# Reordered block products in the output projection and first FF1 block of a Strassen-Winograd matmul, with the fourth product given its own PSUM accumulator

A Trainium2 kernel in Tile, reviewed for correctness before it was run.

## The reference

~~~python
import math
import jax, jax.numpy as jnp
from jax import lax
import numpy as np
D_MODEL = 1024
BATCH = 1
SEQ = 1024
DEPTH = 1
A_HEADS = 4
A_HEAD_DIM = 64
A_WIDTH = A_HEADS * A_HEAD_DIM
IDX_HEADS = 4
IDX_DIM = 64
TOPK_MAX = 256
B_GROUPS = 4
B_WIDTH = 256
B_GROUP_DIM = B_WIDTH // B_GROUPS
CHUNK = 128
C_HEADS = 4
C_HEAD_DIM = 32
C_V_DIM = 2 * C_HEAD_DIM
C_WIDTH = C_HEADS * C_V_DIM
N_BRANCH = 3
D_FF = 4 * D_MODEL
Q_BLOCK = 128
EPS = 1e-6
NEG = -1e30
IN_SIZES = (
    A_WIDTH, A_WIDTH, A_WIDTH,
    IDX_HEADS * IDX_DIM, IDX_DIM, IDX_HEADS,
    2 * B_WIDTH,
    C_HEADS * 2 * C_HEAD_DIM,
    C_HEADS * 2 * C_HEAD_DIM,
    C_WIDTH,
    N_BRANCH * D_MODEL,
)
N_IN = sum(IN_SIZES)
kernel_name = "hybrid_dsa_gmlp_diffattn_gated"
def rms_norm(x, g):
    xf = x.astype(jnp.float32)
    y = xf * lax.rsqrt(jnp.mean(xf * xf, axis=-1, keepdims=True) + EPS)
    return (y * g.astype(jnp.float32)).astype(x.dtype)
def layer_norm(x, g, b):
    xf = x.astype(jnp.float32)
    mu = jnp.mean(xf, axis=-1, keepdims=True)
    xc = xf - mu
    y = xc * lax.rsqrt(jnp.mean(xc * xc, axis=-1, keepdims=True) + EPS)
    return (y * g.astype(jnp.float32) + b.astype(jnp.float32)).astype(x.dtype)
def split_cols(t):
    offs = np.cumsum(np.array(IN_SIZES))[:-1].tolist()
    return jnp.split(t, offs, axis=-1)
def dsa_attention(q, k, v, q_idx, k_idx, w_idx):
    bsz, seq = q.shape[0], q.shape[1]
    n_keys = seq
    top_k = min(TOPK_MAX, n_keys // 4)
    key_pos = jnp.arange(n_keys)
    idx_scale = IDX_DIM ** -0.5
    w_scale = IDX_HEADS ** -0.5
    attn_scale = A_HEAD_DIM ** -0.5
    def block(i):
        t0 = i * Q_BLOCK
        qb = lax.dynamic_slice_in_dim(q, t0, Q_BLOCK, axis=1)
        qib = lax.dynamic_slice_in_dim(q_idx, t0, Q_BLOCK, axis=1)
        wb = lax.dynamic_slice_in_dim(w_idx, t0, Q_BLOCK, axis=1)
        q_pos = t0 + jnp.arange(Q_BLOCK)
        causal = key_pos[None, :] <= q_pos[:, None]
        dots = jnp.einsum('bqhd,bsd->bqhs', qib, k_idx).astype(jnp.float32) * idx_scale
        score = jnp.einsum('bqh,bqhs->bqs', wb.astype(jnp.float32) * w_scale, jax.nn.relu(dots))
        score = jnp.where(causal[None], score, -jnp.inf)
        _, sel = lax.top_k(score, top_k)
        valid = sel <= q_pos[None, :, None]
        kg = jax.vmap(lambda kb, ib: kb[ib])(k, sel)
        vg = jax.vmap(lambda vb, ib: vb[ib])(v, sel)
        logits = jnp.einsum('bqhd,bqkhd->bqhk', qb, kg).astype(jnp.float32) * attn_scale
        logits = jnp.where(valid[:, :, None, :], logits, NEG)
        p = jax.nn.softmax(logits, axis=-1).astype(v.dtype)
        return jnp.einsum('bqhk,bqkhd->bqhd', p, vg)
    out = lax.map(block, jnp.arange(seq // Q_BLOCK))
    return out.transpose(1, 0, 2, 3, 4).reshape(bsz, seq, A_WIDTH)
def chunked_sgu(u, v, ln_g, ln_b, w_s, b_s):
    bsz, seq = u.shape[0], u.shape[1]
    vn = layer_norm(v, ln_g, ln_b)
    vc = vn.reshape(bsz, seq // CHUNK, CHUNK, B_GROUPS, B_GROUP_DIM)
    w_causal = w_s * jnp.tril(jnp.ones((CHUNK, CHUNK), w_s.dtype))
    s = jnp.einsum('gts,bcsgd->bctgd', w_causal, vc) + b_s.T[None, None, :, :, None]
    return u * s.reshape(bsz, seq, B_WIDTH)
def diff_attention(q, k, v, lam, lambda_init, subln_g):
    bsz, seq = q.shape[0], q.shape[1]
    key_pos = jnp.arange(seq)
    scale = C_HEAD_DIM ** -0.5
    def block(i):
        t0 = i * Q_BLOCK
        qb = lax.dynamic_slice_in_dim(q, t0, Q_BLOCK, axis=1)
        q_pos = t0 + jnp.arange(Q_BLOCK)
        causal = key_pos[None, :] <= q_pos[:, None]
        logits = jnp.einsum('bqhcd,bshcd->bhcqs', qb, k).astype(jnp.float32) * scale
        logits = jnp.where(causal[None, None, None], logits, NEG)
        p = jax.nn.softmax(logits, axis=-1)
        a = p[:, :, 0] - lam * p[:, :, 1]
        return jnp.einsum('bhqs,bshe->bqhe', a.astype(v.dtype), v)
    out = lax.map(block, jnp.arange(seq // Q_BLOCK))
    out = out.transpose(1, 0, 2, 3, 4).reshape(bsz, seq, C_HEADS, C_V_DIM)
    out = rms_norm(out, subln_g) * (1.0 - lambda_init)
    return out.reshape(bsz, seq, C_WIDTH)
def setup_inputs(seed: int = 0) -> dict:
    key = jax.random.key(seed)
    ks = jax.random.split(key, 20)
    f32 = jnp.float32
    def nrm(k, shape, scale):
        return jax.random.normal(k, shape, f32) * scale
    def gain(k, shape):
        return 1.0 + 0.01 * jax.random.normal(k, shape, f32)
    return {
        "x": nrm(ks[0], (BATCH, SEQ, D_MODEL), 1.0),
        "attn_norm_g": gain(ks[1], (DEPTH, D_MODEL)),
        "w_in": nrm(ks[2], (DEPTH, D_MODEL, N_IN), D_MODEL ** -0.5),
        "idx_k_norm_g": gain(ks[3], (DEPTH, IDX_DIM)),
        "idx_k_norm_b": nrm(ks[4], (DEPTH, IDX_DIM), 0.01),
        "sgu_norm_g": gain(ks[5], (DEPTH, B_WIDTH)),
        "sgu_norm_b": nrm(ks[6], (DEPTH, B_WIDTH), 0.01),
        "sgu_w_s": nrm(ks[7], (DEPTH, B_GROUPS, CHUNK, CHUNK), CHUNK ** -0.5),
        "sgu_b_s": gain(ks[8], (DEPTH, B_GROUPS, CHUNK)),
        "diff_lambda": nrm(ks[9], (DEPTH, 4, C_HEAD_DIM), 0.1),
        "diff_subln_g": gain(ks[10], (DEPTH, C_V_DIM)),
        "w_branch_a": nrm(ks[11], (DEPTH, A_WIDTH, D_MODEL), A_WIDTH ** -0.5),
        "w_branch_b": nrm(ks[12], (DEPTH, B_WIDTH, D_MODEL), B_WIDTH ** -0.5),
        "w_branch_c": nrm(ks[13], (DEPTH, C_WIDTH, D_MODEL), C_WIDTH ** -0.5),
        "w_out": nrm(ks[14], (DEPTH, D_MODEL, D_MODEL), D_MODEL ** -0.5),
        "mlp_norm_g": gain(ks[15], (DEPTH, D_MODEL)),
        "w_ff1": nrm(ks[16], (DEPTH, D_MODEL, D_FF), D_MODEL ** -0.5),
        "w_ff2": nrm(ks[17], (DEPTH, D_FF, D_MODEL), D_FF ** -0.5),
        "final_norm_g": gain(ks[18], (D_MODEL,)),
    }
def reference(x, attn_norm_g, w_in, idx_k_norm_g, idx_k_norm_b, sgu_norm_g, sgu_norm_b,
              sgu_w_s, sgu_b_s, diff_lambda, diff_subln_g, w_branch_a, w_branch_b,
              w_branch_c, w_out, mlp_norm_g, w_ff1, w_ff2, final_norm_g):
    bsz, seq = x.shape[0], x.shape[1]
    for l in range(DEPTH):
        lambda_init = 0.8 - 0.6 * math.exp(-0.3 * l)
        h = rms_norm(x, attn_norm_g[l])
        proj = h @ w_in[l]
        (a_q, a_k, a_v, i_q, i_k, i_w, b_uv, c_q, c_k, c_v, gates) = split_cols(proj)
        y_a = dsa_attention(
            a_q.reshape(bsz, seq, A_HEADS, A_HEAD_DIM),
            a_k.reshape(bsz, seq, A_HEADS, A_HEAD_DIM),
            a_v.reshape(bsz, seq, A_HEADS, A_HEAD_DIM),
            i_q.reshape(bsz, seq, IDX_HEADS, IDX_DIM),
            layer_norm(i_k, idx_k_norm_g[l], idx_k_norm_b[l]),
            i_w)
        b_act = jax.nn.gelu(b_uv)
        u, v = jnp.split(b_act, 2, axis=-1)
        y_b = chunked_sgu(u, v, sgu_norm_g[l], sgu_norm_b[l], sgu_w_s[l], sgu_b_s[l])
        lq = diff_lambda[l].astype(jnp.float32)
        lam = jnp.exp(jnp.sum(lq[0] * lq[1])) - jnp.exp(jnp.sum(lq[2] * lq[3])) + lambda_init
        y_c = diff_attention(
            c_q.reshape(bsz, seq, C_HEADS, 2, C_HEAD_DIM),
            c_k.reshape(bsz, seq, C_HEADS, 2, C_HEAD_DIM),
            c_v.reshape(bsz, seq, C_HEADS, C_V_DIM),
            lam, lambda_init, diff_subln_g[l])
        g = jax.nn.sigmoid(gates).reshape(bsz, seq, N_BRANCH, D_MODEL)
        merged = (g[:, :, 0] * (y_a @ w_branch_a[l])
                  + g[:, :, 1] * (y_b @ w_branch_b[l])
                  + g[:, :, 2] * (y_c @ w_branch_c[l]))
        x = x + merged @ w_out[l]
        h2 = rms_norm(x, mlp_norm_g[l])
        x = x + jnp.square(jax.nn.relu(h2 @ w_ff1[l])) @ w_ff2[l]
    return rms_norm(x, final_norm_g)
_first_inputs = setup_inputs
def setup_inputs(seed=0):
    import zlib
    import numpy as np
    out = dict(_first_inputs(seed))
    spreads = {}
    factors = {'attn_norm_g': 5.123,
     'idx_k_norm_g': 8.0,
     'idx_k_norm_b': 8.0,
     'sgu_norm_g': 8.0,
     'sgu_norm_b': 8.0,
     'sgu_b_s': 8.0,
     'diff_lambda': 6.073,
     'diff_subln_g': 8.0,
     'mlp_norm_g': 6.857,
     'final_norm_g': 5.853}
    for name, (base, spread) in spreads.items():
        noise = np.random.default_rng([zlib.crc32(name.encode()), seed]).standard_normal(out[name].shape)
        drawn = base * np.exp(spread * noise) if base else spread * noise
        out[name] = __import__('jax').numpy.asarray(drawn.astype(out[name].dtype))
    for name, factor in factors.items():
        out[name] = (out[name] * factor).astype(out[name].dtype)
    return out
_narrow_inputs = setup_inputs
def setup_inputs(seed=0):
    out = dict(_narrow_inputs(seed))
    wider = {'idx_k_norm_g': 3.59,
     'idx_k_norm_b': 4.7,
     'sgu_norm_g': 10.08,
     'sgu_norm_b': 9.67,
     'sgu_b_s': 7.92,
     'diff_subln_g': 12.0,
     'mlp_norm_g': 5.99,
     'final_norm_g': 6.6}
    for name, times in wider.items():
        mean = out[name].mean()
        out[name] = (mean + times * (out[name] - mean)).astype(out[name].dtype)
    return out
_drawn_inputs = setup_inputs
def setup_inputs(seed=0):
    import zlib
    import numpy as np
    out = dict(_drawn_inputs(seed))
    spreads = {}
    factors = {}
    for name, (base, spread) in spreads.items():
        noise = np.random.default_rng([zlib.crc32(name.encode()), seed]).standard_normal(out[name].shape)
        drawn = base * np.exp(spread * noise) if base else spread * noise
        out[name] = __import__('jax').numpy.asarray(drawn.astype(out[name].dtype))
    for name, factor in factors.items():
        out[name] = (out[name] * factor).astype(out[name].dtype)
    return out
~~~

## The kernel before

This version passed the check below.

Parts that the change does not touch are left out, as marked.

~~~python
import math
from contextlib import ExitStack, nullcontext
import concourse.bass as bass
import concourse.tile as tile
from concourse import mybir
from concourse.masks import make_identity
F32 = mybir.dt.float32
F32R = mybir.dt.float32r
BF16 = mybir.dt.bfloat16
F16 = mybir.dt.float16
I32 = mybir.dt.int32
AF = mybir.ActivationFunctionType
ALU = mybir.AluOpType
P = 128
S = 1024
D = 1024
NT = S // P
KC = D // P
D_FF = 4096
TOPK = 256
EPS = 1e-6
NEG = -1e30
LAM_INIT = 0.8 - 0.6 * math.exp(0.0)
INT_MIN = -(2 ** 31)
INT_MAX = 2 ** 31 - 1
GELU_C = math.sqrt(2.0 / math.pi)
O_AQ, O_AK, O_AV, O_IQ, O_IK, O_B, O_CQ, O_CK, O_CV, O_G = (
    0, 256, 512, 768, 1024, 1092, 1604, 1860, 2116, 2372)
IKW = 68
def trunk_kernel(tc, x, attn_g, w_in, ikg, ikb, sgug, sgub, sguw, sgubs, dlam, dsub,
# ... lines 31 to 35 left out
    with ExitStack() as top:
        cst = top.enter_context(tc.tile_pool(name="cst", bufs=1, reuse_waits="tile"))
        bigctx = top.enter_context(ExitStack())
        wp = bigctx.enter_context(tc.tile_pool(name="wp", bufs=1, reuse_waits="tile", side="right"))
        big = bigctx.enter_context(tc.tile_pool(name="big", bufs=4, reuse_waits="tile", side="right"))
        dram = top.enter_context(tc.tile_pool(name="dram", bufs=1, space=bass.MemoryType.DRAM))
# ... lines 42 to 44 left out
        def small(shape, name, bufs=4, dtype=F32):
            return spool[0].tile(shape, dtype, name=name, tag=name, bufs=bufs)
        def hi(t):
            return t.bitcast(F32)
        def load_slab(pool, src, k0, c0, kc, nb, bufs):
# ... lines 50 to 52 left out
            raw = pool.tile(shape, F32, name="wr", tag="wr" + sz, bufs=br)
            dma(raw, src[k0:k0 + kc * P, c0:c0 + nb].rearrange("(k p) n -> p k n", p=P))
            if bh:
                H = pool.tile(shape, F32R, name="wh", tag="wh" + sz, bufs=bh)
                L = pool.tile(shape, F32R, name="wl", tag="wl" + sz, bufs=bl)
            else:
                HL = pool.tile([P, 2, kc, nb], F32R, name="whl", tag="whl" + sz, bufs=bl)
                H, L = HL[:, 0], HL[:, 1]
# ... lines 61 to 74 left out
        ident = cst.tile([P, P], F32, name="ident")
        make_identity(nc, ident)
        nhalf = cst.tile([P, 8], F32, name="nhalf")
# ... lines 78 to 89 left out
        def to_T(hn, i, TH, TL, tpool):
            half, c = divmod(i, 4)
            for cg in range(2):
                tp = tpool.tile([P, 4, P], F32, name="tp", tag="tp")
# ... lines 94 to 99 left out
        def big_pair(name):
            Hs = [big.tile([P, 8, 512], F32R, name=name + "H", tag="big") for _ in range(2)]
            Ls = [big.tile([P, 8, 512], F32R, name=name + "L", tag="big") for _ in range(2)]
            return Hs, Ls
        t_g = {z: [dram.tile([P, S], F32, name="t_%s%d" % (z, j)) for j in range(8)] for z in "abc"}
        y_s = {z: [[dram.tile([P, S], F32, name="y_%s%d%d" % (z, l, c)) for c in range(2)] for l in range(2)]
               for z in "abc"}
        wo_s = {n: [dram.tile([2 * P, 512], F32, name="wo_s%d_%d" % (n, kk)) for kk in range(2)] for n in (4, 5, 6, 7)}
        hH, hL = big_pair("h")
        with ExitStack() as ph:
            p1 = ph.enter_context(tc.tile_pool(name="p1", bufs=1, reuse_waits="tile"))
            spool[0] = p1
            pss = ph.enter_context(tc.tile_pool(name="pss", bufs=3, space=bass.MemoryType.PSUM))
            pst = ph.enter_context(tc.tile_pool(name="pst", bufs=2, space=bass.MemoryType.PSUM))
            pso = ph.enter_context(tc.tile_pool(name="pso", bufs=1, space=bass.MemoryType.PSUM))
            psm = ph.enter_context(tc.tile_pool(name="psm", bufs=2, space=bass.MemoryType.PSUM))
            def stk(name, dtype=F32R):
                return p1.tile([P, S], dtype, name=name, tag="stk", bufs=6)
            NE = 4
            def ebuf(name, dtype=F32):
                return p1.tile([P, S], dtype, name=name, tag="E", bufs=NE)
            def eu(name, dtype=F32):
                return p1.tile([P, 1088], dtype, name=name, tag="Eu", bufs=2)
            def ring(tag, bufs, n, dt=F32):
                def f(name, shape=(P, n), dtype=dt):
                    return p1.tile(list(shape), dtype, name=name, tag=tag, bufs=bufs)
# ... lines 126 to 133 left out
            YW = 2176
            def ybuf(name, dtype=F32R):
                return p1.tile([P, YW], dtype, name=name, tag="y", bufs=2)
            def mmps():
                return psm.tile([P, 512], F32, name="mm", tag="mm")
            def spsum():
                return pss.tile([P, 512], F32, name="S", tag="S")
# ... lines 141 to 146 left out
            wps = pso.tile([P, 512], F32, name="O", tag="O")
            for _ in range(12):
                nc.tensor.matmul(wps, warm[:, 0:P], warm, start=True, stop=True)
            AHEAD = 2
            xts, normed = [], []
            g_bc = stk("g_bc", F32)
            for i in range(NT):
# ... lines 154 to 156 left out
                if i == 0:
# ... lines 158 to 163 left out
                    for s in range(2):
                        raw = wp.tile([P, 4, 256], F32, name="wr", tag="wr1024", bufs=W1[0])
# ... lines 166 to 189 left out
            def tr_chunks(half, w, lo=0):
                H, L = w
                return [(H[:, k, :], L[:, k, :], hH[half][:, k, lo:512], hL[half][:, k, lo:512])
                        for k in range(KC)]
            vscr = {"c": dram.tile([4, P, 8, P], F32, name="cvs"), "a": dram.tile([4, P, 8, P], F32, name="avs")}
# ... lines 195 to 202 left out
            wh_sc = p1.tile([P, NT, 4], F32, name="wh_sc")
            mv = p1.tile([P, NT, 2], F32, name="ikmv")
# ... lines 205 to 214 left out
            cm = p1.tile([P, 2 * S], BF16, name="cm")
# ... lines 216 to 222 left out
            sg_bc = p1.tile([P, 256], F32, name="sg_bc")
            sb_bc = p1.tile([P, 256], F32, name="sb_bc")
            dma(sg_bc, sgug[0].partition_broadcast(P))
            dma(sb_bc, sgub[0].partition_broadcast(P))
            subg = p1.tile([P, 1], F32, name="subg")
# ... lines 228 to 232 left out
            neglam = p1.tile([P, 1], F32, name="neglam")
# ... lines 234 to 237 left out
            wT = p1.tile([P, 4, P], F32, name="wsT")
            tp = pst.tile([P, 4, P], F32, name="tp", tag="tp")
# ... lines 240 to 244 left out
            bsT = p1.tile([P, 4], F32, name="bsT")
            tp = pst.tile([P, 4, P], F32, name="tp", tag="tp")
# ... lines 247 to 258 left out
            for g in range(2):
                tp = pst.tile([P, 4, P], F32, name="tp", tag="tp")
# ... lines 261 to 268 left out
            def new_scr(name):
                return [[dram.tile([P, S], F32, name="%s%d%d" % (name, j, l)) for l in range(2)] for j in range(2)]
            def proj_T(c0, scr, lo0=0, gate=None):
                for jt in range(2):
                    w_ = load_st(c0 + jt * P)
                    for half in range(2):
# ... lines 275 to 278 left out
                        H = st2("stH", (P, 512), F32R)
                        L = st2("stL", (P, 512), F32R)
# ... lines 281 to 292 left out
            QT = list(range(2, NT))
# ... lines 294 to 300 left out
            def index_head(h):
                j, r = divmod(h, 2)
                Q = stk("iQ")
# ... lines 304 to 328 left out
            M = {}
            NQ = len(QT)
            ON_ACT = (7, 6)
            thr = p1.tile([P, NQ], F32, name="selthr")
# ... lines 333 to 340 left out
            def selection():
                for a, i in enumerate(QT):
                    nc.vector.memset(thr[:, a:a + 1], float(P * (i + 1) - TOPK * (2 if i in ON_ACT else 1)))
                K = small([P, NQ], "selK", 1, I32)
# ... lines 345 to 413 left out
            def pv_pair(Pt, j, V, finish):
                O = pso.tile([P, 256], F32, name="O", tag="O")
                last = 2 * j + 1
                for m_ in range(j + 1):
                    blocks = [(kt, q) for kt in (2 * m_, 2 * m_ + 1) for q in range(2) if kt <= 2 * j + q]
                    w = len(blocks) * P
                    tp = pst.tile([P, 4, P], F32, name="tp", tag="tp")
# ... lines 421 to 429 left out
                    H = pt("ptH")
                    L = pt("ptL")
# ... lines 432 to 442 left out
            def softmax_tile(logits, n, mask, scale, name):
                E = ebuf(name)
# ... lines 445 to 458 left out
            def c_attention():
                o_s = [dram.tile([P, 4, 256], F32, name="o_s%d" % g) for g in range(2)]
                scale = 32.0 ** -0.5
                for h in range(4):
# ... lines 463 to 472 left out
                    V = stk("cV")
                    dma(hi(V), vscr["c"][h].rearrange("p k e -> p (k e)"))
                    for j in range(4):
# ... lines 476 to 500 left out
                        def finish(O, lo, j=j, h=h, r1s=r1s):
                            oT = oa("oT", (64, 256))
                            nc.vector.tensor_tensor(oT, O[0:64, :], lo, op=ALU.add)
                            tp = pst.tile([P, 4, P], F32, name="tp", tag="tp")
# ... lines 505 to 512 left out
                for g in range(2):
                    tps = [pst.tile([P, 4, P], F32, name="tp", tag="tp") for _ in range(2)]
# ... lines 515 to 539 left out
            def sgu():
# ... lines 541 to 548 left out
                vn_s = [dram.tile([P, 4, 256], F32, name="vn_s%d" % g) for g in range(2)]
# ... lines 550 to 609 left out
            EARLY = 4
# ... lines 611 to 659 left out
            def a_attention():
                scale = 64.0 ** -0.5
                for h in range(4):
# ... lines 663 to 671 left out
                    V = stk("aV")
# ... lines 673 to 749 left out
            for kk in range(2):
                B = {}
# ... lines 752 to 770 left out
            for raw in raws:
                H, L = [ebuf(nm, F32R).rearrange("p (k n) -> p k n", k=2) for nm in ("waH", "waL")]
# ... lines 773 to 777 left out
            for half in range(2):
                mH[half], mL[half] = [big.tile([P, 8, 512], F32R, name=nm, tag="big") for nm in ("mH", "mL")]
            more = [stk("ta", F32) for _ in range(2)]
            for j in range(8):
                for half in range(2):
                    hs = slice(half * 512, half * 512 + 512)
                    if (2 * j + half) % 3 == 2:
                        t, acc = [more[(2 * j + half) // 3 % 2][:, c * 512:c * 512 + 512] for c in range(2)]
                    else:
                        t, acc = st2("tg"), pt("acc", dtype=F32)
                    dma(t, t_g["a"][j][:, hs])
# ... lines 789 to 794 left out
        FF_PAIRS = D_FF // (2 * P)
        GROUPS = (4, 4, 4, 4)
        a_s = {n: [dram.tile([P, G, 512], F32, name="a_s%d_%d" % (n, g)) for g, G in enumerate(GROUPS)]
               for n in range(1, 8)}
        pair_at = [(g, i) for g, G in enumerate(GROUPS) for i in range(G)]
        x3_s = [dram.tile([P, D], F32, name="x3_s%d" % i) for i in range(NT)]
        with ExitStack() as ph:
            pC0 = ph.enter_context(tc.tile_pool(name="pC0", bufs=1, reuse_waits="tile"))
            def room(n, name, shape=(P, 2, 4, 512), dtype=F32R):
                return (pC0 if n < 3 else pC).tile(list(shape), dtype, name=name, tag="HS%d" % n)
            ptctx = ph.enter_context(ExitStack())
            pT = ptctx.enter_context(tc.tile_pool(name="pT", bufs=1, reuse_waits="tile"))
            def t8(name):
                return pT.tile([P, 4, 512], F32, name=name, tag="t8", bufs=4)
            def w1_cols(t, kh, e):
                for j in range(2):
                    c0 = (2 * j + e) * P
# ... lines 812 to 814 left out
            psm = ptctx.enter_context(tc.tile_pool(name="psm2", bufs=4, reuse_waits="tile", space=bass.MemoryType.PSUM))
            def mmps(tag, shape=(P, 512)):
                return psm.tile(list(shape), F32, name=tag, tag=tag)
            pA = ptctx.enter_context(tc.tile_pool(name="pA", bufs=1, reuse_waits="tile"))
            def weight_split(src, i, eng):
                W = pA.tile([P, 2, 4, 2, P], F32R, name="WS", tag="WS%d" % (i % 3))
                nc.scalar.copy(W[:, 0], src)
                eng.tensor_tensor(W[:, 1], src, hi(W[:, 0]), op=ALU.subtract)
                return W[:, 0], W[:, 1]
            def sum_tile(name):
                return pA.tile([P, 4, 2, P], F32, name=name, tag=name)
            x3 = []
            for i in range(3):
                two = pA.tile([P, 2, D], F32, name="x3", tag="WS%d" % i)
                x3 += [two[:, 0], two[:, 1]]
            x3 += [pA.tile([P, D], F32, name="x3", tag=tag) for tag in ("T1", "T2")]
            with ExitStack() as pw:
                p2 = pw.enter_context(tc.tile_pool(name="p2", bufs=1, reuse_waits="tile"))
                spool[0] = p2
                gm = p2.tile([P, D], F32, name="gm")
                for i in range(NT):
                    dma(x3[i], x[i * P:(i + 1) * P, :])
                dma(gm, mlp_g[0].partition_broadcast(P))
                def token_tile(i, hn):
                    half, c = divmod(i, 4)
                    cs = slice(c * P, (c + 1) * P)
                    for cg in range(2):
                        tp = mmps("x", (P, 4, P))
                        for k in range(4):
                            nc.tensor.transpose(tp[:, k, :], hn[:, (4 * cg + k) * P:(4 * cg + k + 1) * P], ident)
                        if half == 0:
                            dH, dL = HS[cg + 1][:, 0, :, cs], HS[cg + 1][:, 1, :, cs]
                            nc.scalar.copy(dH, tp)
                            nc.vector.tensor_tensor(dL, tp, hi(dH), op=ALU.subtract)
                            if cg == 0:
                                nc.gpsimd.tensor_tensor(A11[:, :, cs], hi(dH), hi(dL), op=ALU.add)
                        elif cg == 0:
                            nc.scalar.copy(A21[:, :, cs], tp)
                        else:
                            nc.scalar.copy(A22[:, :, cs], tp)
                            nc.vector.tensor_tensor(S1[:, :, cs], A21[:, :, cs], tp, op=ALU.add)
                def block_product(n, W, j, ps):
                    prs = split_pairs([(W[0][:, k, j, :], W[1][:, k, j, :], HS[n][:, 0, k, :], HS[n][:, 1, k, :])
                                       for k in range(4)])
                    for m_, (s_, mv_) in enumerate(prs):
                        nc.tensor.matmul(ps, s_, mv_, start=(n in (1, 5, 2) and m_ == 0), stop=(m_ == len(prs) - 1),
                                         skip_group_check=True)
                ORDER0 = (1, 2, 6, 5, 3, 7, 4)
                X = {n: (mH[half][:, k0:k0 + 4], mL[half][:, k0:k0 + 4])
                     for n, half, k0 in ((1, 0, 0), (2, 0, 4), (4, 1, 4))}
                a21, s1, a11, a12 = t8("a21"), t8("s1"), t8("a11"), t8("a12")
                def whole(dst, half, k0):
                    for a in (0, 2):
                        ks = slice(k0 + a, k0 + a + 2)
                        nc.vector.tensor_tensor(dst[:, a:a + 2], hi(mH[half][:, ks]), hi(mL[half][:, ks]), op=ALU.add)
                def comb(dst, x_, y_, op):
                    for a in (0, 2):
                        nc.vector.tensor_tensor(dst[:, a:a + 2], x_[:, a:a + 2], y_[:, a:a + 2], op=op)
                def parts(n, tile_, src):
                    for a in (0, 2):
                        s_ = slice(a, a + 2)
                        nc.scalar.copy(tile_[:, 0, s_], src[:, s_])
                        nc.vector.tensor_tensor(tile_[:, 1, s_], src[:, s_], hi(tile_[:, 0, s_]), op=ALU.subtract)
                    X[n] = tile_[:, 0], tile_[:, 1]
                def token_sums():
                    whole(a21, 1, 0), whole(s1, 1, 4), comb(s1, a21, s1, ALU.add)
                    whole(a11, 0, 0), comb(a21, a11, a21, ALU.subtract), comb(a11, s1, a11, ALU.subtract)
                    parts(6, room(1, "S2w"), a11)
                    parts(5, room(2, "S1w"), s1)
                    yield
                    whole(a12, 0, 4), comb(a12, a12, a11, ALU.subtract)
                    yield
                    parts(3, big.tile([P, 2, 4, 512], F32R, name="S4w", tag="big"), a12)
                    parts(7, big.tile([P, 2, 4, 512], F32R, name="S3w", tag="big"), a21)
                    yield
                def wo_slab(n, kk):
                    if n in wo_s:
                        return load_slab(wp, wo_s[n][kk], 0, 0, 2, 512, W1)
                    kh, e = {1: (0, 0), 2: (1, 0), 3: (1, 1)}[n]
                    return load_slab(wp, w_out, 512 * kh + 256 * kk, 512 * e, 2, 512, W1)
                pieces = [(n, kk) for n in ORDER0 for kk in range(2)]
                slabs = [wo_slab(*pieces[i]) for i in range(2)]
                sums = token_sums()
                next(sums)
                b0, b2 = [None] * 4, [None] * 4
                HS, hns = {}, []
                for at, (n, kk) in enumerate(pieces):
                    if at + 2 < len(pieces):
                        slabs.append(wo_slab(*pieces[at + 2]))
                    if at in (1, 4):
                        next(sums)
                    if at == 8:
                        HS.update({n_: room(n_, "HS%d" % n_) for n_ in (1, 2)})
                        early = pT.tile([P, 2, 4, 256], F32, name="early", tag="t8", bufs=4)
                        B11, B12 = w1_cols(early[:, 0], 0, 0), w1_cols(early[:, 1], 0, 1)
                        A11, S1, A21, A22 = [t8(nm) for nm in ("A11", "S1", "A21", "A22")]
                    if at == 13:
                        def wr():
                            return wp.tile([P, 4, 256], F32, name="wr", tag="wr1024", bufs=W1[0])
                        B21 = w1_cols(wr(), 1, 0)
                        T1 = wr().rearrange("p k (j n) -> p k j n", j=2)
                        nc.vector.tensor_tensor(T1, B12, B11, op=ALU.subtract)
                        WS = [weight_split(B11, 0, nc.gpsimd), weight_split(B21, 1, nc.gpsimd)]
                    wH, wL = slabs[at]
                    for c in range(4):
                        if kk == 0 and n == 1:
                            b0[c] = mmps("b0")
                        elif kk == 0 and n in (2, 5):
                            b2[c] = mmps("x")
                        ps = b2[c] if n in (2, 5, 3) else b0[c]
                        cs = slice(c * P, (c + 1) * P)
                        xH, xL = X[n]
                        prs = split_pairs([(xH[:, 2 * kk + k, cs], xL[:, 2 * kk + k, cs], wH[:, k, :], wL[:, k, :])
                                           for k in range(2)])
                        for m_, (st_, mv_) in enumerate(prs):
                            nc.tensor.matmul(ps, st_, mv_, start=(kk == 0 and n in (1, 2, 5) and m_ == 0),
                                             stop=(kk == 1 and m_ == len(prs) - 1), skip_group_check=True)
                        if kk == 0:
                            continue
                        t_, d_ = {1: (0, 0), 2: (0, 0), 6: (0, 1), 3: (0, 1), 5: (1, 1), 7: (1, 1), 4: (1, 0)}[n]
                        i = 4 * t_ + c
                        xs = x3[i][:, d_ * 512:(d_ + 1) * 512]
                        nc.vector.tensor_tensor(xs, xs, ps, op=ALU.add)
                        if n in (3, 4):
                            dma(x3_s[i], x3[i])
                            hn = p2.tile([P, D], F32, name="hn", tag="hn", bufs=2)
                            rms_apply(x3[i], gm, hn, hn)
                            if n == 3:
                                token_tile(i, hn)
                            else:
                                hns.append(hn)
                                if c >= 2:
                                    token_tile(i - 2, hns[c - 2])
                first = []
                for j in range(2):
                    first.append(mmps("b0"))
                    block_product(1, WS[0], j, first[j])
                    token_tile(6 + j, hns[2 + j])
            pB = None
            ORDER2 = (1, 2, 6, 5, 7, 3, 4)
            G = GROUPS[0]
            def own(name, shape, dtype=F32):
                return pB.tile([P] + shape, dtype, name=name, tag=name)
            def split_tile(side, i):
                if i % 3 == 2:
                    return own("%sS2" % side, [2, G, 512], F32R)
                return room({"a0": 5, "w0": 7, "a1": 4, "w1": 3}["%s%d" % (side, i % 3)], side + "S")
            araws = {}
            def araw(i):
                if i % 3 == 2:
                    return own("araw2", [G, 512])
                if i % 3 == 0:
                    both = room(6, "araw", (P, 2, G, 512), F32)
                    araws[i], araws[i + 1] = both[:, 0], both[:, 1]
                return araws.pop(i)
            def operands():
                at = 0
                for g in range(len(GROUPS)):
                    B = {}
                    for e in range(2):
                        R = room(1 + e, "w2raw", (P, G, 1024), F32)
# ... lines 976 to 980 left out
                    for n in ORDER2:
                        if n == 6:
                            T1, T2 = own("T1b", [G, 512]), own("T2b", [G, 512])
                        raw = araw(at)
                        dma(raw, a_s[n][g])
                        if n == 6:
                            nc.vector.tensor_tensor(T1, B[0, 1], B[0, 0], op=ALU.subtract)
                            nc.vector.tensor_tensor(T2, B[1, 1], T1, op=ALU.subtract)
                        elif n == 7:
                            nc.vector.tensor_tensor(B[0, 1], B[1, 1], B[0, 1], op=ALU.subtract)
                        elif n == 4:
                            nc.vector.tensor_tensor(B[1, 0], B[1, 0], T2, op=ALU.subtract)
                        src = {1: B[0, 0], 2: B[1, 0], 6: T2 if n == 6 else None, 5: T1 if n == 5 else None,
                               7: B[0, 1], 3: B[1, 1], 4: B[1, 0]}[n]
                        both = []
                        for t, s_, eng in ((split_tile("a", at), raw, nc.vector),
                                           (split_tile("w", at), src, nc.gpsimd)):
                            for i in range(G):
                                nc.scalar.copy(t[:, 0, i], s_[:, i])
                                eng.tensor_tensor(t[:, 1, i], s_[:, i], hi(t[:, 0, i]), op=ALU.subtract)
                            both.append(t)
                        at += 1
                        yield g, n, both
            ops2 = operands()
            ready = []
            with ExitStack() as pa:
                WS.append(weight_split(T1, 2, nc.vector))
                bigctx.close()
                pA2 = pa.enter_context(tc.tile_pool(name="pA2", bufs=1, reuse_waits="tile"))
                pC = ph.enter_context(tc.tile_pool(name="pC", bufs=1, reuse_waits="tile", side="right"))
                for n in (4, 3, 5, 7, 6):
                    HS[n] = room(n, "HS%d" % n)
                def half_op(eng, dst, x_, y_, op):
                    for a in (0, 2):
                        eng.tensor_tensor(dst[:, a:a + 2], x_[:, a:a + 2], y_[:, a:a + 2], op=op)
                def split(dst, src):
                    for a in (0, 2):
                        s_ = slice(a, a + 2)
                        nc.scalar.copy(dst[:, 0, s_], src[:, s_])
                        nc.vector.tensor_tensor(dst[:, 1, s_], src[:, s_], hi(dst[:, 0, s_]), op=ALU.subtract)
                def token_side():
                    for c in range(4):
                        cs = slice(c * P, (c + 1) * P)
                        nc.scalar.copy(HS[5][:, 0, :, cs], S1[:, :, cs])
                        nc.vector.tensor_tensor(HS[5][:, 1, :, cs], S1[:, :, cs], hi(HS[5][:, 0, :, cs]),
                                                op=ALU.subtract)
                    yield
                    half_op(nc.vector, S1, S1, A11, ALU.subtract)
                    split(HS[6], S1)
                    yield
                    half_op(nc.vector, A11, A11, A21, ALU.subtract)
                    split(HS[7], A11)
                    yield
                    split(HS[4], A22)
                    yield
                    half_op(nc.vector, A21, hi(HS[2][:, 0]), hi(HS[2][:, 1]), ALU.add)
                    half_op(nc.vector, A21, A21, S1, ALU.subtract)
                    split(HS[3], A21)
                    yield
                ORDER = (1, 2, 5, 6, 7, 4, 3)
                def load_w1(dp):
                    B = {}
                    for kh in range(2):
                        raw = pA2.tile([P, 4, 512], F32, name="wraw", tag="wraw", bufs=2)
                        dma(raw, w_ff1[512 * kh:512 * kh + 512, dp * 512:dp * 512 + 512]
                            .rearrange("(k p) n -> p k n", p=P))
                        rv = raw.rearrange("p k (j e n) -> p k j e n", j=2, e=2)
# ... lines 1048 to 1050 left out
                def weight_side(dp):
                    B = load_w1(dp)
                    i = 7 * dp
                    eng = nc.gpsimd if dp else nc.vector
                    if dp == 0:
                        yield from WS
                    else:
                        yield weight_split(B[0, 0], i, eng)
                        yield weight_split(B[1, 0], i + 1, eng)
                    t1 = sum_tile("T1")
                    nc.vector.tensor_tensor(t1, B[0, 1], B[0, 0], op=ALU.subtract)
                    if dp:
                        yield weight_split(t1, i + 2, eng)
                    t2 = sum_tile("T2")
                    nc.vector.tensor_tensor(t2, B[1, 1], t1, op=ALU.subtract)
                    yield weight_split(t2, i + 3, eng)
                    nc.vector.tensor_tensor(B[0, 1], B[1, 1], B[0, 1], op=ALU.subtract)
                    yield weight_split(B[0, 1], i + 4, eng)
                    nc.vector.tensor_tensor(B[1, 0], B[1, 0], t2, op=ALU.subtract)
                    yield weight_split(B[1, 0], i + 5, eng)
                    yield weight_split(B[1, 1], i + 6, eng)
                def ev(name):
                    return pA2.tile([P, 512], F32, name=name, tag="ev", bufs=5)
                def stream():
                    for dp in range(FF_PAIRS // 2):
                        for n, W in zip(ORDER, weight_side(dp)):
                            yield dp, n, W
                ws = stream()
                queue = [next(ws), next(ws)]
# ... lines 1080 to 1082 left out
                for step_ in range(7 * FF_PAIRS // 2):
                    nxt = next(ws, None)
                    if nxt is not None:
                        queue.append(nxt)
                    next(tok, None)
                    dp, n, W = queue.pop(0)
                    for j in range(2):
                        if n == 1:
                            st[j] = dict(b0=first[j] if dp == 0 else mmps("b0"), b2=None)
                        q = st[j]
                        if n == 5:
                            q["b2"] = mmps("x")
                        ps = mmps("x") if n == 2 else q["b2"] if n in (5, 3) else q["b0"]
                        if n > 1 or dp:
                            block_product(n, W, j, ps)
                        def square(c):
                            nc.scalar.activation(c, c, AF.Relu)
                            nc.scalar.activation(c, c, AF.Square)
                        if n in (1, 6, 7):
                            t = ev("u")
                            nc.scalar.copy(t, ps)
                            q[n] = t
                        if n == 2:
                            a4 = q["a4"] = pT.tile([P, 4, 512], F32, name="a4", tag="t8", bufs=4)
                            nc.vector.tensor_tensor(a4[:, 0, :], q[1], ps, op=ALU.add)
                            square(a4[:, 0, :])
                        elif n == 7:
                            nc.vector.tensor_tensor(q["a4"][:, 3, :], q[7], q["b2"], op=ALU.add)
                            square(q["a4"][:, 3, :])
                        elif n == 4:
                            c21 = q["a4"][:, 2, :]
                            nc.scalar.activation(c21, ps, AF.Relu)
                            nc.scalar.activation(c21, c21, AF.Square)
                            a11, a12, a21, a22 = [q["a4"][:, x_, :] for x_ in range(4)]
                            s4 = q["s4"] = pT.tile([P, 4, 512], F32, name="s4", tag="t8", bufs=4)
                            nc.vector.tensor_tensor(s4[:, 0, :], a21, a22, op=ALU.add)
                            nc.vector.tensor_tensor(s4[:, 1, :], s4[:, 0, :], a11, op=ALU.subtract)
                            nc.vector.tensor_tensor(s4[:, 2, :], a11, a21, op=ALU.subtract)
                            for n_, src in ((1, a11), (4, a22), (5, s4[:, 0, :]), (6, s4[:, 1, :]), (7, s4[:, 2, :])):
                                dma(a_s[n_][pair_at[2 * dp + j][0]][:, pair_at[2 * dp + j][1], :], src)
                        elif n == 3:
                            a12, s4 = q["a4"][:, 1, :], q["s4"]
                            nc.vector.tensor_tensor(a12, q[6], ps, op=ALU.add)
                            square(a12)
                            nc.vector.tensor_tensor(s4[:, 3, :], a12, s4[:, 1, :], op=ALU.subtract)
                            for n_, src in ((2, a12), (3, s4[:, 3, :])):
                                dma(a_s[n_][pair_at[2 * dp + j][0]][:, pair_at[2 * dp + j][1], :], src)
                    if dp == FF_PAIRS // 2 - 1 and n in (1, 2, 7):
                        ready.append(next(ops2))
            ready = ready[2:]
            ptctx.close()
            pB = ph.enter_context(tc.tile_pool(name="pB", bufs=1, reuse_waits="tile"))
            spool[0] = pB
            psB = ph.enter_context(tc.tile_pool(name="psB", bufs=8, reuse_waits="tile", space=bass.MemoryType.PSUM))
            x3 = [pB.tile([P, D], F32, name="x3b_%d" % i) for i in range(NT)]
            gm = pB.tile([P, D], F32, name="gmb")
            last_junk = pB.tile([P, 512], BF16, name="last_junk")
# ... lines 1140 to 1145 left out
            def final_half(i, d_):
                xs, gs = x3[i][:, d_ * 512:d_ * 512 + 512], gm[:, d_ * 512:d_ * 512 + 512]
                ssq = small([P, 1], "fsq%d" % d_, NT)
                nc.scalar.activation(last_junk, xs, AF.Square, accum_out=ssq)
                if i not in half_ms:
                    ms = half_ms[i] = small([P, 1], "fms", NT)
                    nc.vector.tensor_scalar(ms, ssq, 1.0 / D, EPS, op0=ALU.mult, op1=ALU.add)
                    nc.gpsimd.tensor_tensor(xs, xs, gs, op=ALU.mult)
                    return
                ms = small([P, 1], "ms")
                nc.vector.scalar_tensor_tensor(ms, ssq, 1.0 / D, half_ms[i], op0=ALU.mult, op1=ALU.add)
                r = rstd_of(ms, [P, 1], "rstd")
                o_ = (1 - d_) * 512
                nc.scalar.activation(x3[i][:, o_:o_ + 512], x3[i][:, o_:o_ + 512], AF.Copy, scale=r)
                nc.vector.scalar_tensor_tensor(xs, xs, r, gs, op0=ALU.mult, op1=ALU.mult)
                dma(out[i * P:(i + 1) * P, :], x3[i])
            ready.append(next_ops())
            b0, b2 = [None] * 4, [None] * 4
            while ready:
                nxt = next_ops()
                if nxt != 0:
                    ready.append(nxt)
                g, n, (As, Bs) = ready.pop(0)
                if g == 0 and n in (1, 2):
                    for i in range(4 * n - 4, 4 * n):
                        dma(x3[i], x3_s[i])
                if g == 1 and n == 1:
                    dma(gm, fin_g.partition_broadcast(P))
                last = g == len(GROUPS) - 1
                for c in range(4):
                    if n in (1, 2, 5):
                        ps = psB.tile([P, 512], F32, name="fo", tag="fo")
                        if n == 1:
                            b0[c] = ps
                        elif n == 5:
                            b2[c] = ps
                    else:
                        ps = b2[c] if n == 3 else b0[c]
                    cs = slice(c * P, (c + 1) * P)
                    prs = split_pairs([(As[:, 0, i, cs], As[:, 1, i, cs], Bs[:, 0, i, :], Bs[:, 1, i, :])
                                       for i in range(G)])
                    for m_, (s_, mv_) in enumerate(prs):
                        nc.tensor.matmul(ps, s_, mv_, start=(n in (1, 2, 5) and m_ == 0), stop=(m_ == len(prs) - 1),
                                         skip_group_check=True)
                    t_, d_ = {1: (0, 0), 2: (0, 0), 6: (0, 1), 3: (0, 1), 5: (1, 1), 7: (1, 1), 4: (1, 0)}[n]
                    xs = x3[4 * t_ + c][:, d_ * 512:(d_ + 1) * 512]
                    nc.vector.tensor_tensor(xs, xs, ps, op=ALU.add)
                    if last and n in (2, 7):
                        final_half(4 * t_ + c, d_)
                    elif last and n in (3, 4):
                        final_half(4 * t_ + c, d_)
_INS = ["x", "attn_norm_g", "w_in", "idx_k_norm_g", "idx_k_norm_b", "sgu_norm_g", "sgu_norm_b", "sgu_w_s",
        "sgu_b_s", "diff_lambda", "diff_subln_g", "w_branch_a", "w_branch_b", "w_branch_c", "w_out",
        "mlp_norm_g", "w_ff1", "w_ff2", "final_norm_g"]
_OUTS = [((1, S, D), "float32")]
def kernel(**inputs):
# ... lines 1202 to 1208 left out
    for name in _INS:
        a = _np.ascontiguousarray(inputs[name])
        arrays[f"in_{name}_dram"] = a
        args.append(nc.dram_tensor(f"in_{name}_dram", a.shape, _mybir.dt.from_np(a.dtype), kind="ExternalInput").ap())
    for i, (shape, dtype) in enumerate(_OUTS):
        dt = _mybir.dt.from_np(_np.dtype(dtype))
        args.append(nc.dram_tensor(f"out_{i}_dram", shape, dt, kind="ExternalOutput").ap())
# ... lines 1216 to 1220 left out
~~~

## The change

The change moves product 4 (A22 times B21 − T2) to third place of the seven-product sequence, in the w_out stage and in the first FF1 block. Product 4 needs neither token sums nor the running U3, so the PE can start it while VectorE is still building S1 to S4. It gets its own PSUM accumulator, and its result is joined to U3 once product 7 is done. The weight-side T4 is prepared early from the prefetched w_ff1 columns, and the staging ring `ev` grows by one slot.

~~~diff
--- before.py
+++ after.py
@@ -852,18 +852,18 @@
                             nc.scalar.copy(A21[:, :, cs], tp)
                         else:
                             nc.scalar.copy(A22[:, :, cs], tp)
                             nc.vector.tensor_tensor(S1[:, :, cs], A21[:, :, cs], tp, op=ALU.add)
-                def block_product(n, W, j, ps):
+                def block_product(n, W, j, ps, alone=False):
                     prs = split_pairs([(W[0][:, k, j, :], W[1][:, k, j, :], HS[n][:, 0, k, :], HS[n][:, 1, k, :])
                                        for k in range(4)])
                     for m_, (s_, mv_) in enumerate(prs):
-                        nc.tensor.matmul(ps, s_, mv_, start=(n in (1, 5, 2) and m_ == 0), stop=(m_ == len(prs) - 1),
+                        nc.tensor.matmul(ps, s_, mv_, start=((n in (1, 5, 2) or alone) and m_ == 0), stop=(m_ == len(prs) - 1),
                                          skip_group_check=True)
-                ORDER0 = (1, 2, 6, 5, 3, 7, 4)
+                ORDER0 = (1, 2, 4, 6, 5, 3, 7)
                 X = {n: (mH[half][:, k0:k0 + 4], mL[half][:, k0:k0 + 4])
                      for n, half, k0 in ((1, 0, 0), (2, 0, 4), (4, 1, 4))}
-                a21, s1, a11, a12 = t8("a21"), t8("s1"), t8("a11"), t8("a12")
+                a21, s1, a11, s2 = t8("a21"), t8("s1"), t8("a11"), t8("s2")
                 def whole(dst, half, k0):
                     for a in (0, 2):
                         ks = slice(k0 + a, k0 + a + 2)
                         nc.vector.tensor_tensor(dst[:, a:a + 2], hi(mH[half][:, ks]), hi(mL[half][:, ks]), op=ALU.add)
@@ -877,15 +877,18 @@
                         nc.vector.tensor_tensor(tile_[:, 1, s_], src[:, s_], hi(tile_[:, 0, s_]), op=ALU.subtract)
                     X[n] = tile_[:, 0], tile_[:, 1]
                 def token_sums():
                     whole(a21, 1, 0), whole(s1, 1, 4), comb(s1, a21, s1, ALU.add)
-                    whole(a11, 0, 0), comb(a21, a11, a21, ALU.subtract), comb(a11, s1, a11, ALU.subtract)
-                    parts(6, room(1, "S2w"), a11)
+                    whole(a11, 0, 0)
+                    yield
+                    comb(s2, s1, a11, ALU.subtract)
+                    parts(6, room(1, "S2w"), s2)
+                    yield
                     parts(5, room(2, "S1w"), s1)
-                    yield
-                    whole(a12, 0, 4), comb(a12, a12, a11, ALU.subtract)
-                    yield
-                    parts(3, big.tile([P, 2, 4, 512], F32R, name="S4w", tag="big"), a12)
+                    comb(a21, a11, a21, ALU.subtract)
+                    whole(a11, 0, 4), comb(a11, a11, s2, ALU.subtract)
+                    yield
+                    parts(3, big.tile([P, 2, 4, 512], F32R, name="S4w", tag="big"), a11)
                     parts(7, big.tile([P, 2, 4, 512], F32R, name="S3w", tag="big"), a21)
                     yield
                 def wo_slab(n, kk):
                     if n in wo_s:
@@ -900,43 +903,48 @@
                 HS, hns = {}, []
                 for at, (n, kk) in enumerate(pieces):
                     if at + 2 < len(pieces):
                         slabs.append(wo_slab(*pieces[at + 2]))
-                    if at in (1, 4):
+                    if at in (1, 4, 6):
                         next(sums)
-                    if at == 8:
+                    if at == 10:
                         HS.update({n_: room(n_, "HS%d" % n_) for n_ in (1, 2)})
                         early = pT.tile([P, 2, 4, 256], F32, name="early", tag="t8", bufs=4)
                         B11, B12 = w1_cols(early[:, 0], 0, 0), w1_cols(early[:, 1], 0, 1)
                         A11, S1, A21, A22 = [t8(nm) for nm in ("A11", "S1", "A21", "A22")]
                     if at == 13:
                         def wr():
                             return wp.tile([P, 4, 256], F32, name="wr", tag="wr1024", bufs=W1[0])
-                        B21 = w1_cols(wr(), 1, 0)
-                        T1 = wr().rearrange("p k (j n) -> p k j n", j=2)
-                        nc.vector.tensor_tensor(T1, B12, B11, op=ALU.subtract)
+                        B21, B22 = w1_cols(wr(), 1, 0), w1_cols(wr(), 1, 1)
+                        nc.vector.tensor_tensor(B12, B12, B11, op=ALU.subtract)
+                        nc.vector.tensor_tensor(B22, B22, B12, op=ALU.subtract)
                         WS = [weight_split(B11, 0, nc.gpsimd), weight_split(B21, 1, nc.gpsimd)]
+                        T4 = B21
+                        nc.vector.tensor_tensor(T4, B21, B22, op=ALU.subtract)
                     wH, wL = slabs[at]
                     for c in range(4):
                         if kk == 0 and n == 1:
                             b0[c] = mmps("b0")
-                        elif kk == 0 and n in (2, 5):
+                        elif kk == 0 and n in (2, 4, 5):
                             b2[c] = mmps("x")
-                        ps = b2[c] if n in (2, 5, 3) else b0[c]
+                        ps = b2[c] if n in (2, 4, 5, 3) else b0[c]
                         cs = slice(c * P, (c + 1) * P)
                         xH, xL = X[n]
                         prs = split_pairs([(xH[:, 2 * kk + k, cs], xL[:, 2 * kk + k, cs], wH[:, k, :], wL[:, k, :])
                                            for k in range(2)])
                         for m_, (st_, mv_) in enumerate(prs):
-                            nc.tensor.matmul(ps, st_, mv_, start=(kk == 0 and n in (1, 2, 5) and m_ == 0),
+                            nc.tensor.matmul(ps, st_, mv_, start=(kk == 0 and n in (1, 2, 4, 5) and m_ == 0),
                                              stop=(kk == 1 and m_ == len(prs) - 1), skip_group_check=True)
                         if kk == 0:
                             continue
                         t_, d_ = {1: (0, 0), 2: (0, 0), 6: (0, 1), 3: (0, 1), 5: (1, 1), 7: (1, 1), 4: (1, 0)}[n]
                         i = 4 * t_ + c
                         xs = x3[i][:, d_ * 512:(d_ + 1) * 512]
                         nc.vector.tensor_tensor(xs, xs, ps, op=ALU.add)
-                        if n in (3, 4):
+                        if n == 7:
+                            xs = x3[i][:, 0:512]
+                            nc.vector.tensor_tensor(xs, xs, ps, op=ALU.add)
+                        if n in (3, 7):
                             dma(x3_s[i], x3[i])
                             hn = p2.tile([P, D], F32, name="hn", tag="hn", bufs=2)
                             rms_apply(x3[i], gm, hn, hn)
                             if n == 3:
@@ -1003,9 +1011,9 @@
                         yield g, n, both
             ops2 = operands()
             ready = []
             with ExitStack() as pa:
-                WS.append(weight_split(T1, 2, nc.vector))
+                WS.append(weight_split(T4, 2, nc.vector))
                 bigctx.close()
                 pA2 = pa.enter_context(tc.tile_pool(name="pA2", bufs=1, reuse_waits="tile"))
                 pC = ph.enter_context(tc.tile_pool(name="pC", bufs=1, reuse_waits="tile", side="right"))
                 for n in (4, 3, 5, 7, 6):
@@ -1018,8 +1026,10 @@
                         s_ = slice(a, a + 2)
                         nc.scalar.copy(dst[:, 0, s_], src[:, s_])
                         nc.vector.tensor_tensor(dst[:, 1, s_], src[:, s_], hi(dst[:, 0, s_]), op=ALU.subtract)
                 def token_side():
+                    split(HS[4], A22)
+                    yield
                     for c in range(4):
                         cs = slice(c * P, (c + 1) * P)
                         nc.scalar.copy(HS[5][:, 0, :, cs], S1[:, :, cs])
                         nc.vector.tensor_tensor(HS[5][:, 1, :, cs], S1[:, :, cs], hi(HS[5][:, 0, :, cs]),
@@ -1030,15 +1040,14 @@
                     yield
                     half_op(nc.vector, A11, A11, A21, ALU.subtract)
                     split(HS[7], A11)
                     yield
-                    split(HS[4], A22)
-                    yield
                     half_op(nc.vector, A21, hi(HS[2][:, 0]), hi(HS[2][:, 1]), ALU.add)
                     half_op(nc.vector, A21, A21, S1, ALU.subtract)
                     split(HS[3], A21)
                     yield
                 ORDER = (1, 2, 5, 6, 7, 4, 3)
+                ORDER1 = (1, 2, 4, 5, 6, 7, 3)
                 def load_w1(dp):
                     B = {}
                     for kh in range(2):
                         raw = pA2.tile([P, 4, 512], F32, name="wraw", tag="wraw", bufs=2)
@@ -1062,19 +1071,22 @@
                     if dp:
                         yield weight_split(t1, i + 2, eng)
                     t2 = sum_tile("T2")
                     nc.vector.tensor_tensor(t2, B[1, 1], t1, op=ALU.subtract)
-                    yield weight_split(t2, i + 3, eng)
+                    if dp == 0:
+                        yield weight_split(t1, i + 3, eng)
+                    yield weight_split(t2, i + 3 + (dp == 0), eng)
                     nc.vector.tensor_tensor(B[0, 1], B[1, 1], B[0, 1], op=ALU.subtract)
-                    yield weight_split(B[0, 1], i + 4, eng)
-                    nc.vector.tensor_tensor(B[1, 0], B[1, 0], t2, op=ALU.subtract)
-                    yield weight_split(B[1, 0], i + 5, eng)
+                    yield weight_split(B[0, 1], i + 4 + (dp == 0), eng)
+                    if dp:
+                        nc.vector.tensor_tensor(B[1, 0], B[1, 0], t2, op=ALU.subtract)
+                        yield weight_split(B[1, 0], i + 5, eng)
                     yield weight_split(B[1, 1], i + 6, eng)
                 def ev(name):
-                    return pA2.tile([P, 512], F32, name=name, tag="ev", bufs=5)
+                    return pA2.tile([P, 512], F32, name=name, tag="ev", bufs=6)
                 def stream():
                     for dp in range(FF_PAIRS // 2):
-                        for n, W in zip(ORDER, weight_side(dp)):
+                        for n, W in zip(ORDER if dp else ORDER1, weight_side(dp)):
                             yield dp, n, W
                 ws = stream()
                 queue = [next(ws), next(ws)]
                 tok = token_side()
@@ -1091,15 +1103,16 @@
                             st[j] = dict(b0=first[j] if dp == 0 else mmps("b0"), b2=None)
                         q = st[j]
                         if n == 5:
                             q["b2"] = mmps("x")
-                        ps = mmps("x") if n == 2 else q["b2"] if n in (5, 3) else q["b0"]
+                        alone = n == 4 and dp == 0
+                        ps = mmps("x") if n == 2 or alone else q["b2"] if n in (5, 3) else q["b0"]
                         if n > 1 or dp:
-                            block_product(n, W, j, ps)
+                            block_product(n, W, j, ps, alone)
                         def square(c):
                             nc.scalar.activation(c, c, AF.Relu)
                             nc.scalar.activation(c, c, AF.Square)
-                        if n in (1, 6, 7):
+                        if n in (1, 6, 7) or alone:
                             t = ev("u")
                             nc.scalar.copy(t, ps)
                             q[n] = t
                         if n == 2:
@@ -1108,20 +1121,24 @@
                             square(a4[:, 0, :])
                         elif n == 7:
                             nc.vector.tensor_tensor(q["a4"][:, 3, :], q[7], q["b2"], op=ALU.add)
                             square(q["a4"][:, 3, :])
-                        elif n == 4:
-                            c21 = q["a4"][:, 2, :]
+                        c21 = q["a4"][:, 2, :] if n in (4, 7) else None
+                        if n == 7 and dp == 0:
+                            nc.vector.tensor_tensor(c21, q[4], ps, op=ALU.add)
+                            square(c21)
+                        elif n == 4 and dp:
                             nc.scalar.activation(c21, ps, AF.Relu)
                             nc.scalar.activation(c21, c21, AF.Square)
+                        if n == (4 if dp else 7):
                             a11, a12, a21, a22 = [q["a4"][:, x_, :] for x_ in range(4)]
                             s4 = q["s4"] = pT.tile([P, 4, 512], F32, name="s4", tag="t8", bufs=4)
                             nc.vector.tensor_tensor(s4[:, 0, :], a21, a22, op=ALU.add)
                             nc.vector.tensor_tensor(s4[:, 1, :], s4[:, 0, :], a11, op=ALU.subtract)
                             nc.vector.tensor_tensor(s4[:, 2, :], a11, a21, op=ALU.subtract)
                             for n_, src in ((1, a11), (4, a22), (5, s4[:, 0, :]), (6, s4[:, 1, :]), (7, s4[:, 2, :])):
                                 dma(a_s[n_][pair_at[2 * dp + j][0]][:, pair_at[2 * dp + j][1], :], src)
-                        elif n == 3:
+                        if n == 3:
                             a12, s4 = q["a4"][:, 1, :], q["s4"]
                             nc.vector.tensor_tensor(a12, q[6], ps, op=ALU.add)
                             square(a12)
                             nc.vector.tensor_tensor(s4[:, 3, :], a12, s4[:, 1, :], op=ALU.subtract)
~~~

## The check

The check is the build for the chip, then a run in the instruction-level simulator with its race detector on. The run must end, and the outputs must be finite and agree with the reference within bounds. The ways it can end:

A. it passes
B. a data race: two accesses to the same memory (SBUF, PSUM or DRAM) that nothing orders, a PSUM bank conflict among them
C. a semaphore race: a wait that different increments can meet, or an increment or clear that is not ordered with a wait and can change what the wait sees
D. deadlock or hang: instructions wait on each other for ever, whether the build finds the cycle, the simulator stops, or the run times out
E. NaN or inf turns up in an output or on the way
F. wrong values: finite, but they differ from the reference by more than the check allows
G. a read of memory that was never written or still holds another tile's data, or an access out of bounds
H. the build refuses the kernel: no space, an operand or instruction that the hardware rules do not allow, or a check of the builder such as low-precision accumulation
I. the chip stops the program with an error

## The review, before the run

**Algebra, w_out stage.** `b0` now holds P1, then P1+P6, then U3. `b2` is P2, then P4, then P5 and P5+P3. Block (1,0) receives P4 at n=4 and U3 from the second add under `if n == 7`. Block (1,1) receives P5 and then U3. Block (0,1) receives U2 and then P5+P3. All four blocks are right. `start` covers 4 together with 1, 2 and 5.

**`token_sums`.** There are four yields and four `next` calls (initial, then at 1, 4 and 6). X[6] is ready at 1 and used at 6. X[5] is ready at 4 and used at 8. X[3] and X[7] are ready at 6 and used at 10 and 12. `a11` is overwritten with A12 only after S3 and S2 have read it, and `s2` stays intact for S4.

**`big` ring, 4 slots.** S4w and S3w need two slots back. mH[0] and mL[0] are last read by n=2 and by `whole(a11, 0, 4)` at step 4. mH[1] and mL[1] are last read by n=4 at step 5. The writes come at step 6, so there is no cycle.

**HS1/HS2.** S2w is last read at step 7 and S1w at step 9. HS1 and HS2 are declared at 10 and first written by `token_tile` at 11.

**`t8` ring, 4 slots.** The first-write order is early, A11, A21, A22, S1, so S1 must wait for `early`. T1 now lives in `early` (B12), and its last reader is `B22 - B12` at step 13. `weight_split(B11, 0, …)` writes WS0, which held x3[0] and x3[1], both finished at step 11. `early` is therefore freed without needing S1.

**`wr1024`.** Two tiles are live, as before. B21 is split before T4 overwrites it, a tracked write-after-read. T4 is read by `weight_split(T4, 2, …)` before `bigctx.close()`. Its sign, B21 − T2, matches the old `B[1, 0] - t2`.

**FF1, dp=0.** `weight_side` yields B11, B21, T4, T1, T2, T3, B22, which matches `ORDER1 = (1, 2, 4, 5, 6, 7, 3)`. Split indices 0 to 6 keep the WS ring consistent, and dp=1 continues at 7. Each slot's previous reader is traced one step before it is rewritten.

**`token_side`.** The order is HS4, HS5, HS6, HS7, HS3, used at steps 2, 3, 4, 5 and 6. One advance per step puts them in place at steps 0 to 4. Hidden lines could only advance this further.

**a4/s4 slots.** The two a4 tiles need A22 (freed by the HS4 split) and A11 (freed by HS7). The s4 tiles need A21 and S1, freed by HS3. That token work depends on neither a4, `ev` nor PSUM, so it can be scheduled past a blocked a4 write.

**`ev`.** The peak at n=7 is q4, q6 and q7 for two j, which is six tiles in six slots. q1 has gone by then.

**PSUM.** Tag "x" has 4 slots. n=2 and n=4 use two transient ones each, and n=5 holds two. `alone` gives P4 a fresh start. `c21 = q[4] + ps` has only one PSUM input. ACT and DVE both read `b0` at n=7, as `token_tile` already did with `tp`; Tile orders same-bank accesses of two engines within one tile.

**Control flow.** C22 is written before the n==7 block that forms s4. For dp>0 the n==4 path is unchanged, and so is the last dp, where `ops2` starts. `q["a4"]` exists before n=4 because n=2 precedes it.

**Space.** pC0 is 32 KiB, pT 32, pA 32, pA2 16+12 and pC 80, giving 204 KiB plus about 0.6 of visible `cst`. The Trainium skill's SBUF page gives about 208 KiB usable on trn2. The unchanged final phase already totals about 205 KiB plus small tiles, so the extra 2 KiB fits.

**Numerics.** The same products are added in a slightly different order; rounding moves only in the last bits.

The least trusted place is the `t8` ring around `early`, S1 and the two a4 tiles, where five tiles share four slots. It was traced without finding a cycle.

Chances: A 89%, B 2%, C 1%, D 3%, E 0.5%, F 2%, G 1%, H 1%, I 0.5%.

Forecast: A

## The result

The version passed the check. It also gave the right result on a Trainium2 chip.

## Why

The run shows that the version passes the check and gives the right result on a Trainium2 chip. No run with a part left out is shown, so the slips below come from reading the code and were not run.

**P4's accumulator, w_out stage.** P4 used to be added onto U3 in `b0`. It now takes a "x" tile, `ps = b2[c] if n in (2, 4, 5, 3) else b0[c]`, and starts fresh because the start set is `n in (1, 2, 4, 5)`. Had 4 been left out of that set, P4 would be added to whatever the bank still held, such as P2. The Trainium skill's PSUM page says that a matmul without the first flag accumulates where the written bit is set.

**Both targets of U3.** At n=7 the first add feeds block (1,1). The second, on `xs = x3[i][:, 0:512]`, feeds block (1,0), which received P4 at n=4. The store and the norm moved with it: `if n in (3, 7)`. Left at `(3, 4)`, half of the rows would be stored and normalised at step 5, before P5 and U3 arrived. `token_tile` would also be called there, before A21, A22 and S1 are assigned at step 10, so by this reading the build would stop with a Python error.

**Reuse inside `token_sums`.** S2 now has its own tile `s2`, so `a11` can be overwritten with A12. The line `comb(a21, a11, a21, ALU.subtract)` stands before `whole(a11, 0, 4)`. Exchanged, they would make S3 from A12. The calls (initial, then steps 1, 4 and 6) set X[6], X[5], X[3] and X[7] at steps 1, 4, 6 and 6. They are used from steps 6, 8, 10 and 12.

**T4 in place.** The prefetch computes T1 in B12, then T2 in B22, then `nc.vector.tensor_tensor(T4, B21, B22, op=ALU.subtract)` over B21. `weight_split(B21, 1, nc.gpsimd)` comes first in code order, so P2's operand is taken from the old B21 and the overwrite waits for those reads. With the two lines exchanged, P2 would use T4.

**The `t8` ring.** After the token sums it serves `early`, A11, A21, A22 and S1, five tiles in four slots. `early` comes first in code; its readers at step 13 precede the first S1 write, in `token_tile` of half 1. None of those readers needs S1. `weight_split(B11, 0, …)` waits for x3[0] and x3[1], which finish at n=3, steps 10 and 11.

In FF1 the two a4 tiles take the slots freed by A22 and A11. `split(HS[4], A22)` is now first in `token_side`. By the visible calls the HS[7] split stands later in code than the a4 writes of n=2, but it needs neither a4 tile, so it can be scheduled ahead. The two s4 tiles need A21 and S1, released by the HS[3] part of `token_side`, which precedes n=7 in code.

**Matching weights to products.** For dp=0, `weight_side` yields B11, B21, T4, T1, T2, T3 and B22, and `ORDER1` is `(1, 2, 4, 5, 6, 7, 3)`. Split indices run 0 to 6, so dp=1 starts at 7 on the same ring. A missing yield would pair the later products of that block with the wrong weights and leave the last one without any.

**C21 in the first block.** P4 is copied to `q[4]` and joined by `nc.vector.tensor_tensor(c21, q[4], ps, op=ALU.add)`. That has one PSUM input, and it stands before the block that builds s4.

**Not settled.** No timing is shown, so whether TensorE gained anything is open. The lines left out, `load_w1` in part among them, were taken to fit the visible calls. The exact slot each tile received is not shown.

## On a chip

The ScalarE copy and the VectorE `c21` add both read `b0` at n=7, and the Trainium skill's PSUM page says that such reads, if simultaneous, raise an error and mostly return wrong data. The check counts a PSUM bank conflict among its data races, and the version passed it. The chip run gave the right result, which is consistent with those reads being ordered.

## The review in hindsight

The forecast was right. Three steps decided it. The block algebra was followed accumulator by accumulator. The generator calls were counted against the steps that use their tiles. The `t8` ring was walked in first-write order, with `early` shown to be free before S1 needs its slot.

One count is loose: "The peak at n=7 is q4, q6 and q7 for two j, which is six tiles in six slots." In code order, q7 and q4 of j=0 are read before q7 of j=1 is written, so five live tiles are enough. By this reading the sixth slot gives overlap and is not needed to avoid a deadlock; a run with five was not made. The verdict does not depend on it.

The space sum was useful because it checked the enlarged `ev` ring against the whole phase and not against its pool alone.

## What to carry to other kernels

When a product in an accumulation chain moves earlier, follow it through everything keyed to its old place: the start flag, the accumulator it shared, the block that still needs the later partial sum, and the store that assumed it came last. Count generator yields against their consumers, and pair each yielded operand with its product by position. Where more tiles than slots share a ring, list them by first write and show that the last readers of the slot to be freed do not need the waiting tile. For tiles overwritten in place in a Tile kernel, check that each reader of the old value stands earlier in the code.
